# A change to a kernel

A Trainium2 kernel in raw Bass. Each change is traced through the code before it is run; then its result is given, and at the end why.

## The inputs

From the reference program:

~~~python
D_MODEL = 1024
BATCH = 1
SEQ = 512
DEPTH = 1
CTX_LEN = 256
GRID_W = 64
RET_HEADS = 8
RET_DK = 64
RET_DV = 64
QK_WIDTH = RET_HEADS * RET_DK
RET_WIDTH = RET_HEADS * RET_DV
RET_CHUNK = 128
ROPE_PAIRS_PER_AXIS = RET_DK // 4
ROPE_BASE = 10000.0
FNET_GROUPS = 4
FNET_GROUP_DIM = 128
FNET_WIDTH = FNET_GROUPS * FNET_GROUP_DIM
MIX_WIDTH = RET_WIDTH + FNET_WIDTH
Q_OFF = 0
K_OFF = Q_OFF + QK_WIDTH
V_OFF = K_OFF + QK_WIDTH
G_OFF = V_OFF + RET_WIDTH
F_OFF = G_OFF + RET_WIDTH
IN_WIDTH = F_OFF + FNET_WIDTH
PEER_HEADS = 8
PEER_D_KEY = 256
PEER_N_KEYS = 128
PEER_N_EXPERTS = PEER_N_KEYS * PEER_N_KEYS
PEER_TOPK = 16
PEER_BLOCK = 128
N_MOD = 6
EPS = 1e-6
kernel_name = 'hybrid_retention_fnet_peer_dit_layer'
_drawn_inputs = setup_inputs
def setup_inputs(seed: int = 0) -> dict:
    key = jax.random.key(seed)
    ks = jax.random.split(key, 24)
    f32 = jnp.float32
    def nrm(k, shape, scale):
        return jax.random.normal(k, shape, f32) * scale
    def gain(k, shape):
        return 1.0 + 0.05 * jax.random.normal(k, shape, f32)
    base_decay = -(5.0 + jnp.arange(RET_HEADS, dtype=f32)) * np.float32(np.log(2.0))
    return {
        'x': nrm(ks[0], (BATCH, SEQ, D_MODEL), 1.0),
        'c': nrm(ks[1], (BATCH, D_MODEL), 1.0),
        'ctx': nrm(ks[2], (BATCH, CTX_LEN, D_MODEL), 1.0),
        'c_ctx': nrm(ks[3], (D_MODEL,), 1.0),
        'w_ada': nrm(ks[4], (DEPTH, D_MODEL, N_MOD * D_MODEL), 0.5 * D_MODEL ** -0.5),
        'b_ada': nrm(ks[5], (DEPTH, N_MOD * D_MODEL), 0.01),
        'norm_pre_mix': gain(ks[6], (DEPTH, D_MODEL)),
        'norm_post_mix': gain(ks[7], (DEPTH, D_MODEL)),
        'w_in': nrm(ks[8], (DEPTH, D_MODEL, IN_WIDTH), D_MODEL ** -0.5),
        'ret_decay_fwd': base_decay[None, :] + nrm(ks[9], (DEPTH, RET_HEADS), 0.05),
        'ret_decay_bwd': base_decay[None, :] + nrm(ks[10], (DEPTH, RET_HEADS), 0.05),
        'ret_norm_gain': gain(ks[11], (DEPTH, RET_WIDTH)),
        'w_out': nrm(ks[12], (DEPTH, MIX_WIDTH, D_MODEL), MIX_WIDTH ** -0.5),
        'norm_pre_ffn': gain(ks[13], (DEPTH, D_MODEL)),
        'norm_post_ffn': gain(ks[14], (DEPTH, D_MODEL)),
        'peer_w_query': nrm(ks[15], (DEPTH, D_MODEL, PEER_HEADS * PEER_D_KEY), D_MODEL ** -0.5),
        'peer_sub_keys_1': nrm(ks[16], (DEPTH, PEER_N_KEYS, PEER_D_KEY // 2), (PEER_D_KEY // 2) ** -0.5),
        'peer_sub_keys_2': nrm(ks[17], (DEPTH, PEER_N_KEYS, PEER_D_KEY // 2), (PEER_D_KEY // 2) ** -0.5),
        'peer_u': nrm(ks[18], (DEPTH, PEER_N_EXPERTS, D_MODEL), D_MODEL ** -0.5),
        'peer_v': nrm(ks[19], (DEPTH, PEER_N_EXPERTS, D_MODEL), D_MODEL ** -0.5),
    }
def setup_inputs(seed=0):
    import zlib
    import numpy as np
    out = dict(_drawn_inputs(seed))
    spreads = {}
    factors = {'norm_post_ffn': 3.984}
    for name, (base, spread) in spreads.items():
        noise = np.random.default_rng([zlib.crc32(name.encode()), seed]).standard_normal(out[name].shape)
        drawn = base * np.exp(spread * noise) if base else spread * noise
        out[name] = jnp.asarray(drawn.astype(out[name].dtype))
    for name, factor in factors.items():
        out[name] = (out[name] * factor).astype(out[name].dtype)
    return out
~~~

## The kernel

This version passes the check below. Parts that the changes do not touch are left out, as marked.

~~~python
from contextlib import ExitStack
import math
import numpy as np
import concourse.bass as bass
from concourse import mybir
F32 = mybir.dt.float32
F32R = mybir.dt.float32r
U32 = mybir.dt.uint32
F16 = mybir.dt.float16
ALU = mybir.AluOpType
ACT = mybir.ActivationFunctionType
AX = mybir.AxisListType.X
P = 128
D = 1024
KC = D // P
N = 512
TB = N // P
NCTX = 256
CB = NCTX // P
GRID_W = 64
HEADS = 8
# ... lines 22 to 29 left out
PICKS = PH * TOPK
KEYS = 128
EB = 128
# ... lines 33 to 42 stand in the diff
X_BANKS = (2, 3, 4, 5, 6, 7, 2, 3)
X_EARLY = 6
ACT_COLUMNS = (2, 4, 6)
# ... lines 46 to 67 left out
G_EARLY = 9
# ... lines 69 to 99 left out
def gathers_at():
# ... lines 101 to 103 left out
    first = []
# ... lines 105 to 109 left out
C_C, C_BADA, C_NPM, C_NPF, C_POST, C_RET, C_DECP, C_DECH, C_END = 0, 16, 64, 72, 80, 96, 100, 108, 124
ROPE_KINDS = 6
# ... lines 112 to 117 left out
def plan_units():
    units = []
    for piece in (1, 2, 4, 0, 3):
        units += [("in", piece * W512, j) for j in range(4)]
# ... lines 122 to 128 stand in the diff
    es = ExitStack()
    with es:
        def sem(name):
            return es.enter_context(nc.semaphore(name))
        base = 16896
        K = 1024
        rA = base
        rC = rA + 32 * K
        rH = rC + 16 * K
        rD = rH + 8 * K
        rE = rD + 16 * K
        rJ = rE + 32 * K
        rF = rJ + 16 * K
        rG = rF + 16 * K
        rB = rG + 16 * K
        rI = rB + 16 * K
        rS = rI + 16 * K
        small_at = [rS]
        def at(name, offset, shape, dt=F32):
            return nc.alloc_sbuf_tensor_at(name, [P] + shape, dt, offset=offset)
        def small(name, shape, dt=F32):
            size = 4 * int(np.prod(shape))
            t = at(name, small_at[0], shape, dt)
            small_at[0] += -(-size // 64) * 64
            assert small_at[0] <= 229344
            return t
        hT_hi = at("hT_hi", rA, [KC, N], F32R)
        hT_lo = at("hT_lo", rA + 16 * K, [KC, N], F32R)
        q_dec = at("q_dec", rF, [2, 2, N])
        dec_rows = at("dec_rows", rJ + 12 * K, [PAIRS, 2, P])
        ck_w = [at("ck_w_fwd", rB + 12 * K, [CB, W512]), at("ck_w_bwd", rJ + 8 * K, [CB, W512])]
        k_w = [at("k_w_fwd", rB, [TB - 1, W512]), at("k_w_bwd", rB + 6 * K, [TB - 1, W512])]
        state = [at("state_fwd", rE + 16 * K, [TB, PAIRS, P]), at("state_bwd", rE + 24 * K, [TB, PAIRS, P])]
        xs = at("xs", rC, [TB, D])
        tab_raw = at("tab_raw", rC, [T_END])
# ... lines 164 to 177 stand in the diff
        cxT = at("cxT", rB + 8 * K, [KC, NCTX])
        gate = at("gate", rH, [TB, W512])
        gg_mix = at("gg_mix", rA + 24 * K, [D])
        gg_last = at("gg_last", rH + 4 * K, [D])
        raw = at("raw", rD, [RAW, D])
# ... lines 183 to 185 left out
        rows = [at(f"rows{i}", row_at[i], [D]) for i in range(G_EARLY)]
# ... lines 187 to 195 left out
        cx = at("cx", rJ + 8 * K, [CB, D])
# ... lines 197 to 211 left out
        cT_hi = at("cT_hi", rB, [KC, NCTX], F32R)
        cT_lo = at("cT_lo", rB + 8 * K, [KC, NCTX], F32R)
# ... lines 214 to 236 left out
        grp_g = at("grp_g", rF, [BUFS, GRP, ND])
        grp_w = at("grp_w", rF + 24 * K, [BUFS, CHUNKS, GRP, CHUNK])
        x2_back = at("x2_back", rI, [TB, D])
        fin = at("fin", rA, [TB, D])
        fin_sq = at("fin_sq", rD, [D])
        colp = small("colp", [C_END])
# ... lines 243 to 256 stand in the diff
        lg = small("lg", [24])
        lgt = small("lgt", [6, 24])
        ck_pos = small("ck_pos", [2, CB])
        ck_dec = small("ck_dec", [2, CB, HEADS])
        delta = small("delta", [P])
        r_fwd = small("r_fwd", [P])
# ... lines 263 to 268 left out
        row_start = small("row_start", [TOPK])
        low_bits = small("low_bits", [1], U32)
        cp = small("cp", [PICKS], U32)
        sm = small("sm", [TB * PH])
        ids = small("ids", [PICKS], U32)
        sp_w = small("sp_w", [PICKS])
# ... lines 275 to 304 stand in the diff
        qk_tr, qk_taken = sem("qk_tr"), sem("qk_taken")
        dft1_done, y_r, y_l, dft2_done, four_r, four_l = (
            sem("dft1_done"), sem("y_r"), sem("y_l"), sem("dft2_done"), sem("four_r"), sem("four_l"))
# ... lines 308 to 341 left out
        def unit_src(n):
            kind, c0, j = units[n]
            src = dram_k[kind].rearrange("(c p) n -> p c n", p=P)
# ... lines 345 to 370 left out
        @block.sync
        def _(sp):
            def load_unit(n):
# ... lines 374 to 384 stand in the diff
                    sp.wait_ge(dft2_done, GROUPS)
                    sp.dma_start(x2[:], x.rearrange("(b p) d -> p b d", p=P)).then_inc(x_again, 16)
                if n == RAW:
                    sp.dma_start(rope_sb[:], rope).then_inc(tail_in, 16)
                    sp.dma_start(keys_sb[:], keys).then_inc(tail_in, 16)
                load_unit(n)
            sp.wait_ge(xn_done, 10)
            sp.dma_start(x2_dram.rearrange("(b p) d -> p b d", p=P), x2[:]).then_inc(x2_out, 16)
            def load_u(b):
                if b >= U_RING:
                    sp.wait_ge(u_lo, b - U_RING + 1)
# ... lines 396 to 443 left out
        def _(pool):
# ... lines 445 to 465 left out
            pool.memset(row_start[:, 0:1], 0.0).then_inc(iotas, 1)
            for i0, i1, at0, width in ((1, 4, 16, 8), (4, 8, 40, 4), (8, 16, 56, 1)):
# ... lines 468 to 475 stand in the diff
                pool.dma_start(part_w[u % PART_RING][:], w_ada[kc * P:(kc + 1) * P, (2 + g) * D:(3 + g) * D],
                               ).then_inc(part_in[u % PART_RING], 16)
# ... lines 478 to 480 left out
            def rest(b):
                pool.wait_ge(u_hi, b + 1)
                pool.tensor_tensor(ws_lo[b % 2][:], blk_raw[b % U_RING][:], ws_hi[b % 2][:].bitcast(F32),
                                   ALU.subtract).then_inc(u_lo, 1)
# ... lines 485 to 503 left out
        def _(act):
            act.dma_start(colp[:], cols).then_inc(cols_in, 16)
            act.dma_start(ident[:], ident_in).then_inc(ident_ld, 16)
            act.wait_ge(cols_in, 16)
# ... lines 508 to 560 stand in the diff
                    act.wait_ge(*unit_used(s - 2))
                elif s >= SPLIT:
                    act.wait_ge(*unit_used(s - SPLIT))
                act.activation(ws_hi[slot(s)][:], raw[:, n % RAW, :], ACT.Copy).then_inc(split_hi, 1)
            def take_piece(p):
# ... lines 566 to 568 left out
                for tb in (2, 3, 0, 1) if p == 2 else range(TB):
                    src = ps[:, x_banks[p][tb], :]
                    dst = [k_sb[:, tb, :], v_sb[:, tb, :], (low if tb < 2 else up_hi)[:, tb % 2, :], q_sb[:, tb, :]][p]
                    act.activation(dst, src, ACT.Copy).then_inc(proj_taken, 1)
                for cb in range(CB if p < 2 else 0):
# ... lines 574 to 597 stand in the diff
                    act.activation(lgt[:, 0, :], colp[:, C_DECP:C_END], ACT.Exp).then_inc(lg_act, 1)
                if p == 1:
# ... lines 600 to 602 left out
                    act.activation(tab_hi[:], tab_raw[:], ACT.Copy).then_inc(dft_r, 1)
                if p == 3:
# ... lines 605 to 609 left out
                    act.wait_ge(part_done, parts)
# ... lines 611 to 625 left out
            def round_y(g):
                for t in range(2):
# ... lines 628 to 630 left out
                    act.activation(y_hi[:, g % 2, t, 0:FT], ps[:, 2 * g + t, 0:FT], ACT.Copy).then_inc(y_r, 1)
            def round_four(g):
                act.wait_ge(dft2_done, g + 1)
                act.activation(four_hi[:, g, 0:HALF], ps[:, 2 * g, 0:HALF], ACT.Copy)
                act.activation(four_hi[:, g, HALF:N], ps[:, 2 * g, N - 1:HALF - 1:-1], ACT.Copy).then_inc(four_r, 1)
# ... lines 636 to 638 left out
            round_y(2)
            round_four(1)
# ... lines 641 to 647 stand in the diff
                act.activation(ret_sq[:, c2 % 2, :], ps[:, 2 * c2 + 1, :], ACT.Square).then_inc(rsq_done, 1)
            def root_ret(c2):
                act.wait_ge(rms_done, c2 + 1)
                act.activation(ret_rs[:, c2, :], ret_rs[:, c2, :], ACT.Sqrt).then_inc(rrt_done, 1)
            def round_ret(c2):
                act.wait_ge(mixr_done, c2 + 1)
                act.activation(ret_hi[:, c2, :], mix_r[:, c2, :], ACT.Copy).then_inc(ret_r, 1)
            def take_gain(i):
                act.wait_ge(gg_sum, i + 1)
                act.activation((gg_last if i // 2 else gg_mix)[:, i % 2 * 512:i % 2 * 512 + 512], ps[:, GAIN_BANKS[i], :],
# ... lines 658 to 672 stand in the diff
            round_ret(0)
            round_ret(1)
            round_unit(23)
# ... lines 676 to 680 left out
            def square_y(tb, h):
# ... lines 682 to 684 left out
                act.activation(junk2[:, 0, 0:512], ps[:, 2 * tb + h, :], ACT.Square,
                               accum_out=ss[:, 2 * tb + h:2 * tb + h + 1]).then_inc(ysq_done, 1)
# ... lines 687 to 689 left out
            def square_x(tb):
                for h in range(2):
# ... lines 692 to 694 left out
                    act.activation(junk2[:, 1, 0:512], x2[:, tb, h * 512:h * 512 + 512], ACT.Square,
                                   accum_out=ss[:, 8 + 2 * tb + h:9 + 2 * tb + h]).then_inc(xsq_done, 1)
            def root_x(tb):
                act.wait_ge(xms_done, tb + 1)
                act.activation(rs[:, 4 + tb:5 + tb], rs[:, 4 + tb:5 + tb], ACT.Sqrt, scale=1.0 / D).then_inc(xrt_done, 1)
            for tb in range(TB):
# ... lines 701 to 703 left out
                if tb >= 2:
                    round_unit(26 + tb)
                square_x(tb)
                root_x(tb)
            take_gain(2)
            take_gain(3)
# ... lines 710 to 716 stand in the diff
                    last.then_inc(full_hi, 1)
                else:
                    act.wait_ge(full_done, full_count(m))
                    act.activation(hT_hi[:, m, :], full2[:, m, :], ACT.Copy).then_inc(full_hi, 1)
            def take_q(m):
# ... lines 722 to 724 left out
                act.activation(q_t[:, m % 2, :], ps[:, Q_BANKS[m % 2], :], ACT.Copy).then_inc(q_taken, 1)
# ... lines 726 to 756 left out
            def take_w(q):
# ... lines 758 to 761 left out
                for r in range(2):
                    t0 = TOK_STEP * k + 4 * r
                    src = ps[:, 2 + r, :].rearrange("p (t b) -> p b t", t=4)
# ... lines 765 to 800 left out
            for b in range(EB):
# ... lines 802 to 806 left out
                if b % GRP == 0 and b // GRP + BUFS - 1 < GROUPS_V:
                    if b // GRP + BUFS - 1 == GROUPS_V - 1:
                        for half in range(2):
                            act.wait_ge(g_out[half], 16 * (EB // 2))
                    load_group(b // GRP + BUFS - 1)
            act.wait_ge(v_lo, EB)
            for i, tb in enumerate(FIN_ORDER):
                for h in range(2):
# ... lines 815 to 819 left out
                    act.activation(fin_sq[:, 0:512], ps[:, 2 * tb + h, :], ACT.Square,
                                   accum_out=ss[:, 2 * tb + h:2 * tb + h + 1]).then_inc(ysq_done, 1)
                act.wait_ge(yms_done, TB + i + 1)
# ... lines 823 to 840 stand in the diff
                dve.reciprocal(rs[:, first:first + count], rs[:, first:first + count]).then_inc(rs_done, 1)
                dve.wait_ge(rs_done, i + 1)
# ... lines 843 to 908 stand in the diff
                    dve.wait_ge(part_in[u % PART_RING], 16 * (u // PART_RING + 1))
                    if kc == 0:
                        dve.tensor_scalar(part_acc[g][:], part_w[u % PART_RING][:], csil[:, kc, 0:1], None,
                                          ALU.mult).then_inc(part_done, 1)
                    else:
# ... lines 914 to 926 stand in the diff
                    s = tb % 2
                    src = t[:, tb, :].rearrange("p (h a r) -> p h a r", h=HEADS, a=2)
                    one = rope_tmp[:, s, 0, :].rearrange("p (h a r) -> p h a r", h=HEADS, a=2)
                    two = rope_tmp[:, s, 1, :].rearrange("p (h a r) -> p h a r", h=HEADS, a=2)
                    def table(k):
                        return rope_sb[:, tb, kind + k, :].unsqueeze(1).broadcast_to([P, HEADS, 32])
# ... lines 933 to 936 left out
                    for a in range(2):
                        dve.tensor_tensor(one[:, :, a, :], src[:, :, a, :], table(0), ALU.mult).then_inc(rope_step, 1)
                        dve.tensor_tensor(two[:, :, a, :], src[:, :, 1 - a, :], table(1 + a), ALU.mult).then_inc(rope_step, 1)
                    dve.wait_ge(rope_step, rsteps[0] + 4)
                    dve.tensor_tensor(t[:, tb, :], rope_tmp[:, s, 0, :], rope_tmp[:, s, 1, :], ALU.add).then_inc(rope_step, 1)
# ... lines 942 to 1169 left out
            for tb in range(TB):
# ... lines 1171 to 1176 left out
                dve.reciprocal(rs[:, tb:tb + 1], rs[:, tb:tb + 1]).then_inc(yrs_done, 1)
                dve.wait_ge(yrs_done, tb + 1)
                dve.wait_ge(y_scaled, 2 * tb + 2)
                for h in range(2):
                    part = slice(h * 512, h * 512 + 512)
                    dve.scalar_tensor_tensor(x2[:, tb, part], out_tmp[:, tb, part], rs[:, tb:tb + 1], x2[:, tb, part],
                                             ALU.mult, ALU.add).then_inc(x2_done, 1)
                if tb >= 2:
                    rest_unit(26 + tb)
                sum_x(tb)
# ... lines 1187 to 1193 stand in the diff
                    rest_unit(30)
                if m:
                    rest_of(hT_lo[:, m - 1, :], full2[:, m - 1, :], hT_hi[:, m - 1, :], 2 * KC + m - 1)
# ... lines 1197 to 1239 left out
            def search(tb, k, between):
                if tb not in TOP_ORDER[0:2]:
                    best_keys((tb,), (k,), [(h, a) for h in range(PH) for a in range(2)], between)
                first, second = tv[k][:, 0, :, :], tv[k][:, 1, :, :]
# ... lines 1244 to 1385 left out
            for i, tb in enumerate(FIN_ORDER):
# ... lines 1387 to 1393 left out
                dve.scalar_tensor_tensor(rs[:, tb:tb + 1], ss[:, 2 * tb:2 * tb + 1], D * EPS, ss[:, 2 * tb + 1:2 * tb + 2],
                                         ALU.add, ALU.add).then_inc(yms_done, 1)
                gained(1)
                dve.wait_ge(yrt_done, TB + i + 1)
                dve.reciprocal(rs[:, tb:tb + 1], rs[:, tb:tb + 1]).then_inc(yrs_done, 1)
                dve.wait_ge(yrs_done, TB + i + 1)
                dve.wait_ge(y_scaled, 2 * TB + 2 * i + 2)
                for h in range(2):
                    part = slice(h * 512, h * 512 + 512)
                    dve.scalar_tensor_tensor(fin[:, tb, part], fin[:, tb, part], rs[:, tb:tb + 1], x2_back[:, tb, part],
                                             ALU.mult, ALU.add).then_inc(fin_done, 1)
        @block.tensor
        def _(pe):
            def split_mm(o, lh, ll, rh, rl, start, stop):
                pe.matmul(o, lh, rh, start=start, stop=False, skip_group_check=True)
                pe.matmul(o, lh, rl, start=False, stop=False, skip_group_check=True)
                return pe.matmul(o, ll, rh, start=False, stop=stop, skip_group_check=True)
# ... lines 1411 to 1472 stand in the diff
                return hi, lo
            def transpose_pair(m):
                if m >= 4:
                    pe.wait_ge(qk_taken, m - 3)
                for tb in range(TB):
                    src = (k_sb if m < 4 else q_sb)[:, tb, (m % 4) * P:(m % 4 + 1) * P]
                    last = pe.transpose(ps[:, m % 4, tb * P:(tb + 1) * P], src, ident[:])
                last.then_inc(qk_tr, 1)
            def sum_parts(first, last):
                if first == 0:
                    pe.wait_ge(part_done, parts)
# ... lines 1484 to 1518 left out
            for p in range(n_proj):
                for j in range(4):
                    s = 4 * p + j
                    pe.wait_ge(split_lo, s + 1)
                    if p == 4 and j in (1, 2):
                        states(j - 1)
# ... lines 1525 to 1538 stand in the diff
                        if p == 4 and j == 0 and r == 0:
                            pe.wait_ge(mod2_step, 1)
# ... lines 1541 to 1564 left out
            def dft1(g):
                col = slice(g * P, (g + 1) * P)
                for t in range(2):
                    bank = 2 * g + t
# ... lines 1569 to 1614 left out
            def outputs(c2):
                bank = ps[:, 2 * c2 + 1, :]
                pe.wait_ge(qd_done, 2 * c2 + 2)
                pe.wait_ge(st_taken, 4 * TB)
                for d in range(2):
                    for c in range(TB):
                        tok = slice(c * P, (c + 1) * P)
                        pe.matmul(bank[:, tok], state[d][:, c if d == 0 else TB - 1 - c, c2, :],
                                  q_dec[:, c2 % 2, d, tok], start=d == 0 and c == 0, stop=False,
                                  skip_group_check=True)
# ... lines 1625 to 1663 left out
            def out_part(s, tb, start, stop):
                half, j = OUT_UNITS[s - 20]
                hi, lo = unit_k(s)
# ... lines 1667 to 1719 left out
            def query_part(m, kc):
                s = 28 + m
                hi = ws_hi[slot(s)][:].rearrange("p (c n) -> p c n", c=KC)
                lo = ws_lo[slot(s)][:].rearrange("p (c n) -> p c n", c=KC)
# ... lines 1724 to 1752 left out
            def products(b, p, free):
# ... lines 1754 to 1756 left out
                hi = ws_hi[p][:].rearrange("p (c n) -> p c n", c=KC)
                lo = ws_lo[p][:].rearrange("p (c n) -> p c n", c=KC)
# ... lines 1759 to 1828 left out
def tables():
    rows = N // GRID_W
# ... lines 1831 to 1838 left out
    rope = np.ascontiguousarray(kinds.reshape(TB, P, ROPE_KINDS, 32).transpose(1, 0, 2, 3))
# ... lines 1840 to 1846 left out
    small = np.concatenate([np.cos(a), -np.sin(a), np.sin(a)], axis=1) / 256.0
# ... lines 1848 to 1853 left out
    fourier = np.concatenate([big, small, perm[0], perm[1], odd], axis=1)
    return rope, np.ascontiguousarray(fourier.astype(f)), np.eye(P, dtype=f)
def layout(x, c, ctx, c_ctx, w_ada, b_ada, norm_pre_mix, norm_post_mix, w_in, ret_decay_fwd, ret_decay_bwd,
# ... lines 1857 to 1861 left out
    dec = np.stack([np.asarray(ret_decay_fwd)[0], np.asarray(ret_decay_bwd)[0]])
    dec_pairs = np.repeat(dec.reshape(2, PAIRS, 2).transpose(2, 0, 1).reshape(2, 2 * PAIRS), DH, axis=0)
    dec_heads = np.broadcast_to(dec.reshape(1, 2 * HEADS), (P, 2 * HEADS))
    cols = np.concatenate([cc, col(b_ada[0], 6 * KC), col(norm_pre_mix[0], KC), col(norm_pre_ffn[0], KC),
                           col(norm_post_mix[0], KC), col(norm_post_ffn[0], KC), col(ret_norm_gain[0], PAIRS), dec_pairs,
# ... lines 1867 to 1874 stand in the diff
def kernel(**inputs):
    import concourse.bacc as bacc
    from concourse.bass_utils import run_bass_kernel_spmd
    nc = bacc.Bacc("TRN2", target_bir_lowering=False, num_devices=1)
    arrays = {n: np.ascontiguousarray(a) for n, a in layout(**inputs).items()}
# ... lines 1880 to 1887 left out
~~~

## The check

Each version is built for the chip and then run in the instruction-level simulator with its race detector on. The run must end, and the outputs must be finite and agree with the reference within bounds. A version can fail by a data race, a semaphore race, a deadlock, NaN or inf, wrong values, a read of memory that it has not written, or a refusal by the build. The simulator fills memory that was never written with NaN and refuses most reads of bytes that still belong to an earlier tile. The race detector takes semaphore waits and drains, with what follows from them, as order. Queue order serves between TensorE's matmuls and transposes, except in the row-tile case below; on another engine it does not order a compute instruction's write after an earlier compute instruction's read, whatever the distance. It also counts as data races, when nothing orders them, two engines on one PSUM bank and 32-partition quadrant, reads included; two matmuls from different row tiles of one tiling mode into one bank and quadrant; and two Pool instructions in which different Q7 cores both read or both write the same 16 partitions, the cores being counted from each operand's start partition. A wait on an engine's compute instruction covers its earlier compute instructions. Most reads of SBUF or PSUM bytes last written under another tensor's name are refused, padding included.

## Change 1, to the kernel above

~~~diff
--- before.py
+++ after.py
@@ -33,10 +33,7 @@
 NEG = -3.0e38
 RAW = 4
 SPLIT = 4
-ADA_WHOLE = 2
-ADA_HALVES = 2
-WARM = 12
-KEEP = 2
+WARM = 9
 PART_RING = 4
 OUT_UNITS = ((0, 2), (0, 3), (1, 2), (1, 3), (0, 0), (0, 1), (1, 0), (1, 1))
 Q_BANKS = (0, 1)
@@ -122,7 +119,7 @@
     units += [("out", half * W512, j) for half, j in OUT_UNITS]
     units += [("q", c * P, 0) for c in range(2 * PH)]
     return units
-def build(nc, x, ctxt, cols, w_ada, w_in, w_out, w_q, keys, u_t, u_nat, v_nat, rope, fourier, ident_in,
+def build(nc, x, ctxt, cols, ada_mix, w_ada, w_in, w_out, w_q, keys, u_t, u_nat, v_nat, rope, fourier, ident_in,
           out, g_dram, w_dram, x2_dram):
     units = plan_units()
     n_units = len(units)
@@ -164,14 +161,10 @@
         tab_lo = at("tab_lo", rC, [T_END], F32R)
         tab_hi = at("tab_hi", rC + 8 * K, [T_END], F32R)
         x2 = at("x2", rC, [TB, D])
-        ada_w = [at(f"ada_w{k}", rE + 8 * K * k if k < 4 else rF + 8 * K * (k - 4), [2 * D]) for k in range(KC)]
-        ada_hi = [None] * ADA_WHOLE + [at(f"ada_hi{i + ADA_WHOLE}", (rA, rA + 8 * K, rB, rH, rJ, rA)[i], [2 * D], F32R)
-                                       for i in range(KC - ADA_WHOLE)]
-        ada_lo = [None] * ADA_WHOLE + [at(f"ada_lo{k}", rE + 8 * K * k if k < 4 else rF + 8 * K * (k - 4), [2 * D], F32R)
-                                       for k in range(ADA_WHOLE, KC)]
-        mod_rows = at("mod_rows", rI, [2 * D])
-        junk_x = at("junk_x", rA + 16 * K, [D])
-        part_w = [at(f"part_w{i}", (rJ + 8 * K, rJ + 12 * K, rI + 8 * K, rI + 12 * K)[i], [D]) for i in range(PART_RING)]
+        ada_at = (rF, rF + 8 * K, rG, rG + 8 * K, rJ, rI + 8 * K, rI, rH)
+        ada_w = [at(f"ada_w{kc}", ada_at[kc], [KC, 2, P]) for kc in range(KC)]
+        junk_x = at("junk_x", rA + 12 * K, [D])
+        part_w = [at(f"part_w{i}", (rI + 8 * K, rI + 12 * K, rJ + 8 * K, rJ + 12 * K)[i], [D]) for i in range(PART_RING)]
         part_acc = [at(f"part_acc{g}", (rH if g < 2 else rF) + 4 * K * (g % 2), [D]) for g in range(4)]
         diag = [at("diag0", rG + 8 * K, [D]), at("diag1", rB + 8 * K, [D])]
         xT = at("xT", rA + 16 * K, [KC, N])
@@ -243,14 +236,12 @@
         ident = small("ident", [P])
         rope_sb = small("rope_sb", [TB, ROPE_KINDS, 32])
         csil = small("csil", [KC, 4])
-        csil_r = small("csil_r", [KC, 4], F32R)
         ones = small("ones", [P])
         mod2 = small("mod2", [4, KC])
         mod2_a = small("mod2_a", [KC])
         keys_sb = small("keys_sb", [2, KEYS])
         mod_a = small("mod_a", [KC, 2])
         mod_b = small("mod_b", [2 * KC, 2])
-        mod_t = small("mod_t", [2 * KC, 2])
         ss = small("ss", [16])
         rs = small("rs", [8])
         blocks = small("blocks", [P])
@@ -275,30 +266,30 @@
         sp_act = small("sp_act", [PICKS])
         sp_coef = small("sp_coef", [PICKS])
         guard = small("guard", [1])
-        junk = at("junk", rJ + 4 * K, [D])
+        junk = at("junk", rA + 8 * K, [D])
         full2 = at("full2", rI, [KC, N])
         junk2 = at("junk2", rB, [2, D])
         ps = es.enter_context(nc.psum_tensor("ps", [P, 8, 512], F32))
         y_banks = ps[:].rearrange("p (t h) n -> p t (h n)", h=2)
         wide = y_banks[:, TB - 1, :]
+        ada_sums = [ps[:, 5 if kc == 1 else 7, NCTX:NCTX + 4].rearrange("p (s t) -> p s t", s=2) for kc in range(KC)]
         eq = ps[:, 2:6, :].rearrange("p b n -> p (b n)").rearrange("p (h k a) -> p h k a", h=PH, k=TOPK)
-        cols_in, ident_ld, x_in, cx_in = sem("cols_in"), sem("ident_ld"), sem("x_in"), sem("cx_in")
+        cols_in, ident_ld, cx_in = sem("cols_in"), sem("ident_ld"), sem("cx_in")
+        x_in = [sem(f"x_in{tb}") for tb in range(TB)]
         tail_in, dft_in, x_again = sem("tail_in"), sem("dft_in"), sem("x_again")
         ada_in = [sem(f"ada_in{k}") for k in range(KC)]
         part_in = [sem(f"part_in{i}") for i in range(PART_RING)]
         raw_in = [sem(f"raw_in{i}") for i in range(RAW)]
-        ada_r, ada_l = sem("ada_r"), sem("ada_l")
         ada_used, split_hi, split_lo, split_used = (
             sem("ada_used"), sem("split_hi"), sem("split_lo"), sem("split_used"))
         iotas, silu_done, lg_step = sem("iotas"), sem("silu_done"), sem("lg_step")
-        ada_done, rows_out, modc_done, part_done = sem("ada_done"), sem("rows_out"), sem("modc_done"), sem("part_done")
+        part_done = sem("part_done")
         mod2_sum, mod2_step, diag_done, gg_sum = sem("mod2_sum"), sem("mod2_step"), sem("diag_done"), sem("gg_sum")
-        xt_taken, ct_taken = sem("xt_taken"), sem("ct_taken")
         lg_act = sem("lg_act")
         mod_step = sem("mod_step")
         sq_done, ms_done, rt_done, rs_done = sem("sq_done"), sem("ms_done"), sem("rt_done"), sem("rs_done")
         xn_done = sem("xn_done")
-        tr_done, full_done, full_hi, full_lo = sem("tr_done"), sem("full_done"), sem("full_hi"), sem("full_lo")
+        tr_done, ctr_done, full_done, full_hi, full_lo = sem("tr_done"), sem("ctr_done"), sem("full_done"), sem("full_hi"), sem("full_lo")
         proj_taken, f_rest, rope_step = sem("proj_taken"), sem("f_rest"), sem("rope_step")
         turned = sem("turned")
         dft_r, dft_l = sem("dft_r"), sem("dft_l")
@@ -374,11 +365,19 @@
                 if n >= RAW:
                     sp.wait_ge(split_lo, n - RAW + 1)
                 sp.dma_start(unit_dst(n), unit_src(n)).then_inc(raw_in[n % RAW], 16)
-            sp.dma_start(xs[:], x.rearrange("(b p) d -> p b d", p=P)).then_inc(x_in, 16)
+            def load_ada(kc):
+                sp.dma_start(ada_w[kc][:], ada_mix[kc:kc + 1, :, :].rearrange("a p n -> p (a n)")).then_inc(ada_in[kc], 16)
+            for tb in range(TB):
+                sp.dma_start(xs[:, tb, :], x[tb * P:(tb + 1) * P, :]).then_inc(x_in[tb], 16)
+            load_ada(0)
+            load_unit(0)
             sp.dma_start(cx[:], ctxt.rearrange("(b p) d -> p b d", p=P)).then_inc(cx_in, 16)
-            for kc in range(KC):
-                sp.dma_start(ada_w[kc][:], w_ada[kc * P:(kc + 1) * P, 0:2 * D]).then_inc(ada_in[kc], 16)
-            for n in range(n_units):
+            for j in range(1, RAW):
+                load_ada(2 * j - 1)
+                load_ada(2 * j)
+                load_unit(j)
+            load_ada(KC - 1)
+            for n in range(RAW, n_units):
                 if n == 8:
                     sp.dma_start(tab_raw[:], fourier).then_inc(dft_in, 16)
                 if n == 20 + RAW:
@@ -468,8 +467,10 @@
                 pool.iota(row_start[:, i0:i1], [[width, i1 - i0]], base=at0, channel_multiplier=0,
                           allow_small_or_imprecise_dtypes=True).then_inc(iotas, 1)
             pool.iota(low_bits[:], [[0, 1]], base=15, channel_multiplier=0).then_inc(iotas, 1)
-            pool.wait_ge(tr_done, 2 * KC)
+            pool.wait_ge(ada_used, 6)
             for u in range(parts):
+                if u == 2:
+                    pool.wait_ge(ctr_done, KC)
                 if u >= PART_RING:
                     pool.wait_ge(part_done, u - PART_RING + 1)
                 g, kc = divmod(u, KC)
@@ -508,53 +509,23 @@
             act.wait_ge(iotas, 1)
             act.activation(csil[:, :, 0:2], colp[:, C_C:C_BADA].rearrange("p (c t) -> p c t", t=2),
                            ACT.Silu).then_inc(silu_done, 1)
-            act.wait_ge(silu_done, 1)
-            act.activation(csil_r[:, :, 0:2], csil[:, :, 0:2], ACT.Copy).then_inc(silu_done, 1)
-            def squares(srcs, first):
-                for m, (src, bank) in enumerate(srcs):
-                    if first + m:
-                        act.wait_ge(sq_done, first + m)
-                    act.activation(junk[:], src, ACT.Square, accum_out=ss[:, bank:bank + 1]).then_inc(sq_done, 1)
             act.activation(guard[:], csil[:, 0, 2:3], ACT.Sqrt)
-            act.wait_ge(x_in, 16)
-            squares([(xs[:, tb, :], tb) for tb in range(2)], 0)
+            def square(src, bank, done):
+                if done:
+                    act.wait_ge(sq_done, done)
+                act.activation(junk[:], src, ACT.Square, accum_out=ss[:, bank:bank + 1]).then_inc(sq_done, 1)
+            act.wait_ge(x_in[0], 16)
+            square(xs[:, 0, :], 0, 0)
+            act.wait_ge(x_in[2], 16)
+            square(xs[:, 2, :], 2, 1)
             act.wait_ge(ms_done, 3)
             act.activation(rs[:, 0:TB], ss[:, 0:TB], ACT.Sqrt).then_inc(rt_done, 1)
-            act.wait_ge(cx_in, 16)
-            squares([(cx[:, tb, :], TB + tb) for tb in range(CB)], 2)
-            act.wait_ge(ms_done, 4)
-            act.activation(rs[:, TB:TB + CB], ss[:, TB:TB + CB], ACT.Sqrt).then_inc(rt_done, 1)
             def round_full(src, dst, m):
                 act.wait_ge(full_done, m + 1)
                 act.activation(dst, src, ACT.Copy).then_inc(full_hi, 1)
-            def take_x(kc):
-                act.wait_ge(tr_done, 2 * kc + 1)
-                act.activation(xT[:, kc, :], ps[:, 4 + 2 * kc % 4, :], ACT.Copy).then_inc(xt_taken, 1)
-            def round_ada(kc, cols=slice(0, 2 * D)):
-                act.wait_ge(ada_in[kc], 16)
-                if kc == KC - 1:
-                    act.wait_ge(ada_used, ADA_WHOLE + 1)
-                act.activation(ada_hi[kc][:, cols], ada_w[kc][:, cols], ACT.Copy).then_inc(ada_r, 1)
-            take_x(0)
-            take_x(1)
-            round_ada(2)
-            take_x(2)
-            take_x(3)
-            round_ada(3)
-            round_ada(4)
-            take_x(4)
-            take_x(5)
-            round_ada(5)
-            round_ada(6)
-            take_x(6)
-            take_x(7)
-            for half in range(ADA_HALVES):
-                round_ada(KC - 1, slice(half * D, half * D + D))
             def round_unit(n):
                 s = n
                 raw_ready(act, n)
-                if s < SPLIT:
-                    act.wait_ge(ada_used, s + 1)
                 if 20 <= s < 20 + SPLIT:
                     act.wait_ge(ret_done, 2 if s == 20 else PAIRS)
                 elif s in (18, 19):
@@ -574,24 +545,31 @@
                     src = ps[:, c_banks[p][cb], :]
                     act.activation([ck_sb, cv_sb][p][:, cb, :], src, ACT.Copy,
                                    scale=[DH ** -0.5, 1.0][p]).then_inc(proj_taken, 1)
+            def round_column(kc, context):
+                if context:
+                    round_full(cxT[:, kc, :], cT_hi[:, kc, :], 2 * kc + 1)
+                else:
+                    round_full(xT[:, kc, :], hT_hi[:, kc, :], 2 * kc)
             round_unit(0)
-            act.wait_ge(ada_used, KC)
-            act.activation(mod_rows[0:4, 0:D], ps[0:4, 0:2, :].rearrange("p a n -> p (a n)"),
-                           ACT.Copy).then_inc(rows_out, 1)
-            act.wait_ge(ada_done, 1)
-            act.activation(mod_rows[0:4, D:3 * 512], ps[0:4, 2, :], ACT.Copy).then_inc(rows_out, 1)
+            round_column(0, False)
+            act.wait_ge(cx_in, 16)
+            square(cx[:, 0, :], TB, 2)
+            act.wait_ge(ms_done, 5)
+            act.activation(rs[:, TB:TB + CB], ss[:, TB:TB + CB], ACT.Sqrt).then_inc(rt_done, 1)
+            for kc in range(KC):
+                round_column(kc, True)
+                if kc + 1 < KC:
+                    round_column(kc + 1, False)
+                if kc % 2 == 0 and kc < KC - 2:
+                    round_unit(kc // 2 + 1)
             for p in range(n_proj):
                 for j in range(4):
                     if p == n_proj - 1 and j == 2:
                         act.wait_ge(expo_done, HEADS)
                         act.activation(mask[:], mask[:], ACT.Exp).then_inc(mask_done, 1)
                         take_piece(p - 1)
-                    if p or j:
+                    if p:
                         round_unit(4 * p + j)
-                    if p == 0:
-                        for kc in range(2 * j, 2 * j + 2):
-                            round_full(xT[:, kc, :], hT_hi[:, kc, :], 2 * kc)
-                            round_full(cxT[:, kc, :], cT_hi[:, kc, :], 2 * kc + 1)
                 if 0 < p < n_proj - 1:
                     take_piece(p - 1)
                 if p == 0:
@@ -641,7 +619,7 @@
             round_y(3)
             round_four(2)
             round_four(3)
-            def square(c2):
+            def square_ret(c2):
                 act.wait_ge(ret_done, c2 + 1)
                 if c2 >= 2:
                     act.wait_ge(rsum_done, c2 - 1)
@@ -658,15 +636,15 @@
                                ACT.Copy).then_inc(gg_step, 1)
             act.wait_ge(dft1_done, 8)
             take_gain(0)
-            square(0)
+            square_ret(0)
             root_ret(0)
-            square(1)
+            square_ret(1)
             round_unit(20)
             root_ret(1)
-            square(2)
+            square_ret(2)
             take_gain(1)
             root_ret(2)
-            square(3)
+            square_ret(3)
             round_unit(21)
             round_unit(22)
             root_ret(3)
@@ -710,7 +688,7 @@
             round_unit(30)
             for m in range(KC):
                 if m in ACT_COLUMNS:
-                    act.wait_ge(tr_done, 2 * KC + m + 1)
+                    act.wait_ge(tr_done, KC + m + 1)
                     for dst in (full2[:, m, :], hT_hi[:, m, :]):
                         last = act.activation(dst, ps[:, X_BANKS[m], :], ACT.Identity, bias=mod2[:, 1, m:m + 1],
                                               scale=mod2_a[:, m:m + 1])
@@ -823,18 +801,15 @@
                 act.activation(rs[:, tb:tb + 1], rs[:, tb:tb + 1], ACT.Sqrt, scale=1.0 / D).then_inc(yrt_done, 1)
         @block.vector
         def _(dve):
-            dve.wait_ge(silu_done, 2)
-            dve.tensor_tensor(csil_r[:, :, 2:4], csil[:, :, 0:2], csil_r[:, :, 0:2].bitcast(F32),
-                              ALU.subtract).then_inc(silu_done, 1)
-            dve.wait_ge(x_in, 16)
-            for tb in (2, 3):
-                if tb == 3:
-                    dve.wait_ge(ms_done, 1)
-                dve.tensor_tensor_reduce(junk_x[:], xs[:, tb, :], xs[:, tb, :], 1.0, 0.0, ALU.mult, ALU.add,
-                                         ss[:, tb:tb + 1]).then_inc(ms_done, 1)
-            def scaled(i, t, first, count):
-                dve.wait_ge(sq_done, 2 * i + 2)
-                dve.wait_ge(ms_done, 2 + i)
+            dve.wait_ge(silu_done, 1)
+            def square(src, bank, done):
+                if done:
+                    dve.wait_ge(ms_done, done)
+                dve.tensor_tensor_reduce(junk_x[:], src, src, 1.0, 0.0, ALU.mult, ALU.add,
+                                         ss[:, bank:bank + 1]).then_inc(ms_done, 1)
+            def scaled(i, t, first, count, by_act, by_dve):
+                dve.wait_ge(sq_done, by_act)
+                dve.wait_ge(ms_done, by_dve)
                 dve.tensor_scalar(ss[:, first:first + count], ss[:, first:first + count], 1.0 / D, EPS, ALU.mult,
                                   ALU.add).then_inc(ms_done, 1)
                 dve.wait_ge(rt_done, i + 1)
@@ -843,66 +818,40 @@
                 for tb in range(count):
                     dve.tensor_scalar(t[:, tb, :], t[:, tb, :], rs[:, first + tb:first + tb + 1], None,
                                       ALU.mult).then_inc(xn_done, 1)
-            scaled(0, xs, 0, TB)
-            scaled(1, cx, TB, CB)
+            dve.wait_ge(x_in[1], 16)
+            square(xs[:, 1, :], 1, 0)
+            dve.wait_ge(x_in[3], 16)
+            square(xs[:, 3, :], 3, 1)
+            scaled(0, xs, 0, TB, 2, 2)
             steps = [0]
             def lgs(ins):
                 steps[0] += 1
                 ins.then_inc(lg_step, 1)
                 dve.wait_ge(lg_step, steps[0])
-            def modulation(bank, bada, gain):
-                rows = ps[:, bank, 0:8 * KC].rearrange("p (c t) -> p c t", t=4)
-                bias = colp[:, bada:bada + 2 * KC].unsqueeze(2).broadcast_to([P, 2 * KC, 2])
-                dve.tensor_tensor(mod_t[:], rows[:, :, 0:2], bias, ALU.add).then_inc(mod_step, 1)
-                dve.wait_ge(mod_step, 1)
-                dve.tensor_tensor(mod_b[:], rows[:, :, 2:4], mod_t[:], ALU.add).then_inc(mod_step, 1)
-                dve.wait_ge(mod_step, 2)
-                dve.scalar_tensor_tensor(mod_a[:], mod_b[:, KC:2 * KC, :], 1.0,
-                                         colp[:, gain:gain + KC].unsqueeze(2).broadcast_to([P, KC, 2]),
-                                         ALU.add, ALU.mult).then_inc(mod_step, 1)
-                dve.wait_ge(mod_step, 3)
-            def take_context(kc):
-                dve.wait_ge(tr_done, 2 * kc + 2)
-                dve.tensor_copy(cxT[:, kc, :], ps[:, 4 + (2 * kc + 1) % 4, 0:NCTX]).then_inc(ct_taken, 1)
-            def rest_ada(kc, half=0, cols=slice(0, 2 * D)):
-                dve.wait_ge(ada_r, kc - ADA_WHOLE + 1 + half)
-                dve.tensor_tensor(ada_lo[kc][:, cols], ada_w[kc][:, cols], ada_hi[kc][:, cols].bitcast(F32),
-                                  ALU.subtract).then_inc(ada_l, 1)
-            for kc in range(4):
-                take_context(kc)
-            rest_ada(2)
-            rest_ada(3)
-            take_context(4)
-            take_context(5)
-            for kc in range(4, KC - 1):
-                rest_ada(kc)
-            for half in range(ADA_HALVES):
-                rest_ada(KC - 1, half, slice(half * D, half * D + D))
-            take_context(6)
-            take_context(7)
-            dve.wait_ge(ada_done, 1)
-            dve.wait_ge(rows_out, 1)
-            dve.tensor_copy(mod_rows[0:4, 3 * 512:2 * D], ps[0:4, 3, :]).then_inc(rows_out, 1)
             def rest_unit(n):
                 dve.wait_ge(split_hi, n + 1)
                 dve.tensor_tensor(ws_lo[slot(n)][:], raw[:, n % RAW, :], ws_hi[slot(n)][:].bitcast(F32),
                                   ALU.subtract).then_inc(split_lo, 1)
-            rest_unit(0)
-            dve.wait_ge(modc_done, 1)
-            modulation(4, C_BADA, C_NPM)
+            def modulation(kc):
+                dve.wait_ge(ada_used, kc + 1)
+                dve.tensor_tensor(mod_b[:, kc::KC, :], ada_sums[kc],
+                                  colp[:, C_BADA + kc:C_BADA + 2 * KC:KC].unsqueeze(2).broadcast_to([P, 2, 2]),
+                                  ALU.add).then_inc(mod_step, 1)
+                dve.wait_ge(mod_step, 2 * kc + 1)
+                dve.tensor_scalar(mod_a[:, kc, :], mod_b[:, KC + kc, :], 1.0, colp[:, C_NPM + kc:C_NPM + kc + 1], ALU.add,
+                                  ALU.mult).then_inc(mod_step, 1)
+                dve.wait_ge(mod_step, 2 * kc + 2)
+            def modulated(kc, context):
+                t, src = ((xT, ps[:, 6, :]), (cxT, ps[:, 7, 0:NCTX]))[context]
+                dve.wait_ge((tr_done, ctr_done)[context], kc + 1)
+                dve.tensor_scalar(t[:, kc, :], src, mod_a[:, kc, context:context + 1], mod_b[:, kc, context:context + 1],
+                                  ALU.mult, ALU.add).then_inc(full_done, 1)
             def rest_of(dst, src, hi, m):
                 dve.wait_ge(full_hi, m + 1)
                 dve.tensor_tensor(dst, src, hi.bitcast(F32), ALU.subtract).then_inc(full_lo, 1)
-            def modulated(kc):
-                for m, t in ((2 * kc, xT), (2 * kc + 1, cxT)):
-                    if kc == 0:
-                        dve.wait_ge(xt_taken, KC)
-                        dve.wait_ge(ct_taken, KC)
-                    dve.tensor_scalar(t[:, kc, :], t[:, kc, :], mod_a[:, kc, m % 2:m % 2 + 1],
-                                      mod_b[:, kc, m % 2:m % 2 + 1], ALU.mult, ALU.add).then_inc(full_done, 1)
-            def modulated_rest(kc):
-                for m, t, hi, lo in ((2 * kc, xT, hT_hi, hT_lo), (2 * kc + 1, cxT, cT_hi, cT_lo)):
-                    rest_of(lo[:, kc, :], t[:, kc, :], hi[:, kc, :], m)
+            def modulated_rest(kc, context):
+                t, hi, lo = ((xT, hT_hi, hT_lo), (cxT, cT_hi, cT_lo))[context]
+                rest_of(lo[:, kc, :], t[:, kc, :], hi[:, kc, :], 2 * kc + context)
             def add_parts(i):
                 for u in part_group(i):
                     g, kc = divmod(u, KC)
@@ -914,13 +863,22 @@
                         dve.wait_ge(part_done, u)
                         dve.scalar_tensor_tensor(part_acc[g][:], part_w[u % PART_RING][:], csil[:, kc, 0:1],
                                                  part_acc[g][:], ALU.mult, ALU.add).then_inc(part_done, 1)
-            for j in range(4):
-                modulated(2 * j)
-                modulated_rest(2 * j)
-                modulated(2 * j + 1)
-                modulated_rest(2 * j + 1)
-                if j < 3:
-                    rest_unit(j + 1)
+            modulation(0)
+            modulated(0, 0)
+            rest_unit(0)
+            modulated_rest(0, 0)
+            dve.wait_ge(cx_in, 16)
+            square(cx[:, 1, :], TB + 1, 3)
+            scaled(1, cx, TB, CB, 3, 4)
+            for kc in range(KC):
+                modulated(kc, 1)
+                modulated_rest(kc, 1)
+                if kc + 1 < KC:
+                    modulation(kc + 1)
+                    modulated(kc + 1, 0)
+                    modulated_rest(kc + 1, 0)
+                if kc % 2 == 0 and kc < KC - 2:
+                    rest_unit(kc // 2 + 1)
             rsteps = [0]
             def rope(t, kind, tbs):
                 for tb in tbs:
@@ -1187,7 +1145,7 @@
             scaled_x(TB - 1)
             for m in range(KC + 1):
                 if m < KC and m not in ACT_COLUMNS:
-                    dve.wait_ge(tr_done, 2 * KC + m + 1)
+                    dve.wait_ge(tr_done, KC + m + 1)
                     dve.tensor_scalar(full2[:, m, :], ps[:, X_BANKS[m], :], mod2_a[:, m:m + 1], mod2[:, 1, m:m + 1],
                                       ALU.mult, ALU.add).then_inc(full_done, 1)
                 if m == 3:
@@ -1411,62 +1369,30 @@
             def keep_busy(count):
                 for _ in range(count):
                     pe.matmul(ps[:, 7, :], ones[:], ones[:, 0:1].broadcast_to([P, 512]), start=True, stop=True)
-            def ada_chunk(kc):
+            def ada_products(kc):
                 pe.wait_ge(ada_in[kc], 16)
-                for n in range(4):
-                    last = pe.matmul(ps[0:4, n, :], csil[:, kc, :], ada_w[kc][:, n * 512:(n + 1) * 512],
-                                     start=kc == 0, stop=False, skip_group_check=True)
+                if kc >= 2:
+                    pe.wait_ge(full_done, 2 * kc)
+                for s in range(2):
+                    for k in range(KC):
+                        last = pe.matmul(ada_sums[kc][:, s, :], ada_w[kc][:, k, s, :], csil[:, k, 0:2], start=k == 0,
+                                         stop=k == KC - 1, skip_group_check=True)
                 last.then_inc(ada_used, 1)
-            def ada_split(kc):
-                halves = ADA_HALVES if kc == KC - 1 else 1
-                for half in range(halves):
-                    cols = range(half * 4 // halves, (half + 1) * 4 // halves)
-                    pe.wait_ge(ada_r, kc - ADA_WHOLE + 1 + half)
-                    for n in cols:
-                        pe.matmul(ps[0:4, n, :], csil_r[:, kc, :], ada_hi[kc][:, n * 512:(n + 1) * 512], start=False,
-                                  stop=False, skip_group_check=True)
-                    pe.wait_ge(ada_l, kc - ADA_WHOLE + 1 + half)
-                    for n in cols:
-                        last = pe.matmul(ps[0:4, n, :], csil_r[:, kc, :], ada_lo[kc][:, n * 512:(n + 1) * 512],
-                                         start=False, stop=kc == KC - 1, skip_group_check=True)
-                    if half < halves - 1:
-                        last.then_inc(ada_used, 1)
-                last.then_inc(ada_used if kc < KC - 1 else ada_done, 1)
-            def transposed(kc):
-                for m in (2 * kc, 2 * kc + 1):
-                    if m < 2:
-                        pe.wait_ge(xn_done, (TB, TB + CB)[m])
-                    if m >= 4:
-                        pe.wait_ge(ct_taken if m % 2 else xt_taken, kc - 1)
-                    for tb in range(CB if m % 2 else TB):
-                        src = (cx if m % 2 else xs)[:, tb, kc * P:(kc + 1) * P]
-                        last = pe.transpose(ps[:, 4 + m % 4, tb * P:(tb + 1) * P], src, ident[:])
-                    last.then_inc(tr_done, 1)
+            def transposed(kc, context):
+                if kc:
+                    pe.wait_ge(full_done, 2 * kc - 1 + 2 * context)
+                else:
+                    pe.wait_ge(xn_done, (TB, TB + CB)[context])
+                for tb in range(CB if context else TB):
+                    src = (cx if context else xs)[:, tb, kc * P:(kc + 1) * P]
+                    last = pe.transpose(ps[:, 6 + context, tb * P:(tb + 1) * P], src, ident[:])
+                last.then_inc((tr_done, ctr_done)[context], 1)
             pe.wait_ge(iotas, 2)
             keep_busy(WARM)
             pe.wait_ge(silu_done, 1)
-            ada_chunk(0)
+            ada_products(0)
             pe.wait_ge(ident_ld, 16)
-            for kc in range(4):
-                transposed(kc)
-            ada_chunk(1)
-            transposed(4)
-            transposed(5)
-            pe.wait_ge(silu_done, 3)
-            ada_split(2)
-            ada_split(3)
-            transposed(6)
-            transposed(7)
-            for kc in range(4, KC):
-                ada_split(kc)
-            pe.wait_ge(xt_taken, KC - 1)
-            for ch in range(2 * KC):
-                if ch % KC == 0:
-                    pe.wait_ge(rows_out, 1 if ch == 0 else 3)
-                last = pe.transpose(ps[:, 4, 4 * ch:4 * ch + 4], mod_rows[0:4, ch * P:(ch + 1) * P], ident[0:4, 0:4])
-            last.then_inc(modc_done, 1)
-            pe.wait_ge(ct_taken, KC)
-            keep_busy(KEEP)
+            transposed(0, 0)
             def unit_k(s):
                 hi = ws_hi[slot(s)][:].rearrange("p (c n) -> p c n", c=2)
                 lo = ws_lo[slot(s)][:].rearrange("p (c n) -> p c n", c=2)
@@ -1525,14 +1451,29 @@
                     hi, lo = unit_k(s)
                     rows_of = [(hT_hi, hT_lo, tb, x_banks[p][tb]) for tb in range(TB)]
                     rows_of += [(cT_hi, cT_lo, cb, c_banks[p][cb]) for cb in range(len(c_banks[p]))]
-                    for kk in range(2 if p == 0 else 0):
-                        kc = 2 * j + kk
-                        for r, (th, tl, tb, bank) in enumerate(rows_of):
-                            if r in (0, TB):
-                                pe.wait_ge(full_lo, 2 * kc + 1 + r // TB)
-                            last = split_mm(ps[:, bank, :], th[:, kc, tb * P:(tb + 1) * P],
-                                            tl[:, kc, tb * P:(tb + 1) * P], hi[:, kk, :], lo[:, kk, :], kc == 0,
-                                            kc == KC - 1)
+                    def row_product(kc, r):
+                        th, tl, tb, bank = rows_of[r]
+                        return split_mm(ps[:, bank, :], th[:, kc, tb * P:(tb + 1) * P], tl[:, kc, tb * P:(tb + 1) * P],
+                                        hi[:, kc % 2, :], lo[:, kc % 2, :], kc == 0, kc == KC - 1)
+                    for kc in range(2 * j, 2 * j + 2) if p == 0 else ():
+                        if kc:
+                            transposed(kc, 1)
+                            if kc + 1 < KC:
+                                transposed(kc + 1, 0)
+                        pe.wait_ge(full_lo, 2 * kc + 1)
+                        for r in range(TB):
+                            if kc and r == 2 and kc + 1 < KC:
+                                ada_products(kc + 1)
+                            row_product(kc, r)
+                        if kc == 0:
+                            transposed(1, 0)
+                            ada_products(1)
+                            transposed(0, 1)
+                        pe.wait_ge(full_lo, 2 * kc + 2)
+                        for r in range(TB, TB + CB):
+                            if kc == 0 and r == TB + 1:
+                                pe.wait_ge(mod_step, 3)
+                            last = row_product(kc, r)
                     for r, (th, tl, tb, bank) in enumerate(rows_of if p else ()):
                         if j == 0 and bank_free[p][r]:
                             pe.wait_ge(proj_taken, bank_free[p][r])
@@ -1867,8 +1808,10 @@
                            dec_heads], axis=1)
     keys = np.stack([np.asarray(peer_sub_keys_1)[0].T, np.asarray(peer_sub_keys_2)[0].T], axis=1)
     u_t = np.asarray(peer_u)[0].reshape(EB, P, KC, P).transpose(0, 3, 2, 1).reshape(EB, P, D)
+    ada = np.asarray(w_ada)[0]
+    ada_mix = ada[:, 0:2 * D].reshape(KC, P, 2, KC, P).transpose(3, 1, 0, 2, 4).reshape(KC, P, 2 * D)
     rope, fourier, ident = tables()
-    return {"x": np.asarray(x)[0], "ctxt": np.asarray(ctx)[0], "cols": cols, "w_ada": np.asarray(w_ada)[0],
+    return {"x": np.asarray(x)[0], "ctxt": np.asarray(ctx)[0], "cols": cols, "ada_mix": ada_mix, "w_ada": ada,
             "w_in": np.asarray(w_in)[0], "w_out": np.asarray(w_out)[0],
             "w_q": np.asarray(peer_w_query)[0], "keys": keys, "u_t": u_t, "u_nat": np.asarray(peer_u)[0], "v_nat": np.asarray(peer_v)[0],
             "rope": rope, "fourier": fourier, "ident_in": ident}
~~~

### Trace

1. Hunks in order.
 - Constants: `ADA_*` and `KEEP` go, `WARM = 9`.
 - `build` gains `ada_mix`.
 - Layout: `ada_w` becomes eight 8 KiB tiles at rF, rF+8K, rG, rG+8K, rJ, rI+8K, rI, rH. `junk_x` moves to rA+12K, `part_w` is permuted, and `mod_rows`, `ada_hi` and `ada_lo` go.
 - Smalls: `csil_r` and `mod_t` go. `junk` moves to rA+8K, and `ada_sums` sits in bank 5 or 7 at columns 256:260.
 - Semaphores: `x_in` becomes four, `ctr_done` is new, and the xt/ct/rows/ada_r/ada_l ones go.
 - SP: x in four DMAs, ada tiles between units 0..3, then the loop from `RAW`.
 - Pool: waits `ada_used` 6, and `ctr_done` 8 at u == 2.
 - ACT, DVE and PE: pre-mix rebuilt column by column, modulation read straight from PSUM banks 6 and 7. `tr_done` later counts from KC.
 - Host: `ada_mix` is laid out.

2. Does `ada_mix` hold the right weights? The reshape gives (k_in, p, s, kc_out, n), and `transpose(3, 1, 0, 2, 4)` gives (kc_out, p, k_in, s, n). `ada_w[kc][:, k, s, :]` is then a 128x128 stationary with `csil[:, k, 0:2]` moving, output [P, 2]. `mod_b[:, kc::KC, :]` takes s = 0 at kc and s = 1 at KC+kc, and the bias slice has two entries with step KC. The values agree. The DMA pairs a [P, 8, 2, 128] tile with a [P, 2048] source, equal in count; whether the builder objects is not shown.

3. Statistics. ACT squares xs 0 and 2 (sq_done 1, 2), DVE squares xs 1 and 3 (ms_done 1, 2). `scaled(0, xs, 0, TB, 2, 2)` waits both and raises ms_done to 3, which ACT awaits before Sqrt. DVE's in-place scaling of xs 0 and 2 is covered by sq_done 2, which lies behind ACT's x_in waits. For the context, ACT makes sq_done 3 and DVE ms_done 4, then `scaled(1, cx, TB, CB, 3, 4)` makes 5, which ACT awaits. The counts match.

4. `junk` is at rA+8K (hT_hi columns 4, 5) and `junk_x` at rA+12K (columns 6, 7). ACT writes hT_hi 4..7 only after `act.wait_ge(ms_done, 5)`, which implies sq_done 3 and ms_done 4. Closed. xT starts at rA+16K and is clear of both.

5. Bank 7. `ada_products(0)` writes it, and `modulation(0)` reads it after ada_used 1. `transposed(0, 1)` waits xn_done 6, which DVE reaches after that read. At kc = 1, `transposed(1, 1)` waits full_done 3, past the bank 7 read at 2. `ada_products(2)` waits full_done 4, the (1, 1) read. `transposed(2, 1)` waits full_done 5, after `modulation(2)`. The last trip repeats this: `ada_products(7)` waits 14, `transposed(7, 1)` waits 15. The order holds.

6. Bank 5 holds only `ada_sums[1]`. If the context rows of piece 0 use it (`c_banks` is left out), `pe.wait_ge(mod_step, 3)` before r == TB+1 puts that product after DVE's read. Bank 6: `transposed(1, 0)` waits full_done 1, `transposed(2, 0)` waits 3, `transposed(7, 0)` waits 13. Each follows the preceding x column's read. On has_written: the second `start` in bank 7 clears only bits of sums that are complete, and the Trainium skill's PSUM page says data stays.

7. Could the engines lock? PE at s = 0 runs kc 0 and 1. DVE's kc = 0 trip needs ctr_done 1, ada_used 2 and tr_done 2, all issued in PE's kc = 0. It then does `rest_unit(1)`, so split_lo 2 lets PE into s = 1. PE's kc = 2 issues `transposed(3, 0)` and `ada_products(3)`, so DVE reaches `rest_unit(2)`. For kc = 4 the same gives `rest_unit(3)` and split_lo 4. ACT takes columns and units in DVE's order. No cycle.

8. Part tiles. part_w0 and part_w1 lie on ada_w5, covered by ada_used 6. part_w2 and part_w3 lie on cx, covered by ctr_done 8 at u == 2. part_acc0/1 on rH lie on ada_w7, and DVE has passed ada_used 8 in `modulation(7)`. The removed `ada_used` waits in `round_unit` protected ada tiles in rE; none is there now.

9. Who else writes where a source stays live longer? xs is at rC, 16 KiB, and so is `tab_raw`. SP issues `sp.dma_start(tab_raw[:], fourier)` at n == 8 with no wait of its own. Its only gate is `sp.wait_ge(split_lo, n - RAW + 1)` from `load_unit(7)`: split_lo 4. Before the change, `rest_unit(3)` came behind `xt_taken` KC, so every transpose of xs was over.

10. Now split_lo 4 is `rest_unit(3)`, at the end of DVE's kc = 4 trip. DVE has by then run `modulated(5, 0)`, that is tr_done 6 and full_done 11. PE still has `transposed(6, 0)`, waiting full_done 11, and `transposed(7, 0)`, waiting full_done 2*7-1 = 13. The 13th is `modulated(6, 0)`, which DVE issues in its kc = 5 trip, after `rest_unit(3)`. ACT's `round_unit(3)` likewise follows `round_column(5, False)`. So the last read of xs comes after the event that releases the DMA, and nothing makes the DMA wait for it.

11. Do the bytes meet? `transposed(7, 0)` reads xs[:, 0, 896:1024], bytes 3584..4095 of rC, and in block 1 bytes 7680..8191. `T_END` is left out. `tab_hi` is placed 8 KiB above `tab_lo`, and the table joins big, small (three blocks), two permutations and odd, so it very likely exceeds 896 columns. The block 0 read then lies inside the DMA's destination. The earlier ring loads give no help: completion of raw DMAs is not awaited by SP, and none of them depends on tr_done 8.

12. Weighing: steps 2 to 8 find the counts, banks and part tiles sound, apart from the DMA shape pairing left unproved. The fault is the Fourier table DMA into rC, unordered against PE's transposes of xs columns 6 and 7, on every schedule in the detector's terms. If the table landed early the values would also be wrong, but the race is expected to be reported first. The forecast is a data race in SBUF.

Verdict before the run: it fails with a data race (chance of passing: 7 in 100).

### Result

The version failed with a data race.

~~~text
RaceCondition: Single-core race (core 0)
WRITE(tab_raw_60) without proper synchronization with prior op READ(xs_59) which is PE instruction #232, but this WRITE is only synchronized with PE instructions through #217. The current op is SDMA packets on HWDGE queue of SP (qSPDynamicHW) engines 0,1,2,3,4,5,6,7,8,9,10,11,12,13,14,15 (#23 on engine 0).
Prior Instruction I-8226 :  PE Matmult wait:S[full_done]>=11 out=[dt.float32@ps_set+3072:[[4096, 128], [1, 128]]] in=[dt.float32@ident_173_set:[[128, 128], [1, 128]], dt.float32@xs_59_set+768:[[4096, 128], [1, 128]]] start_tensor_calc=True stop_tensor_calc=True is_transpose=True tile_size=(128, 128) tile_position=(0, 0) 
Current Instruction I-239 :  SP DMACopy out=[dt.float32@tab_raw_60_set:[[1930, 128], [1, 1930]]] in=[dt.float32@fourier_set:[[1930, 128], [1, 1930]]] queue=qSPDynamicHW mode=Copy oob_is_err=True cce_op=AluOpType.bypass single_packet=False ant_dge_precooked=True  update:S[dft_in]+=16
~~~

## Trying a fix

Steps 9 to 11 found this fault. PE #232 is the first matmul of `transposed(6, 0)`: `full_done>=11`, bank 6, `xs` column 768. The `tab_raw` DMA is ordered only through PE #217. Its 1930 columns also reach column 7 of block 1. The write needs a wait for `tr_done` at `KC`.

~~~diff
--- before.py
+++ after.py
@@ -380,4 +380,5 @@
             for n in range(RAW, n_units):
                 if n == 8:
+                    sp.wait_ge(tr_done, KC)
                     sp.dma_start(tab_raw[:], fourier).then_inc(dft_in, 16)
                 if n == 20 + RAW:
~~~

The eighth `tr_done` sits on the last transpose of `transposed(7, 0)`, so all reads of `xs` precede the DMA. Units 0 to 7 are issued before the new wait, and PE reaches that transpose within unit 3, so no cycle arises. Later increments come from PE after the counted ones. The remaining risk is a second fault in left-out users of the moved tiles or banks; the traced parts look sound, so a pass is likely. Chance of passing: 83 in 100.

The patched version passed the check.

The patched version passed, and so the wait cures the fault in the simulator; it was not run on a chip. The eighth `tr_done` is the last x transpose, and one wait on it covers columns 6 and 7 alike. The wait gives up only an overlap: the table's DMA can no longer start before those transposes end. All of the change stays.

## Why change 1 failed

The deciding rule comes from the message: a write needs order after an earlier read of the same bytes, and a count that merely permits the read does not show it finished. Before the change, `dve.wait_ge(xt_taken, KC)` supplied that order. A chip is exposed too: the bytes really overlap, and by the Trainium skill's DMA page semaphore waits happen on the issuing sequencer, which here has none that covers these reads. Whether values go wrong there has not been tried.

The trace in hindsight. The forecast was right. Steps 9 and 10 decided it, and both hold on a recount: `load_unit(7)` waits `split_lo` 7-4+1 = 4, and DVE's kc = 4 trip ends at `full_done` 11, short of the 13 that `transposed(7, 0)` needs.

Step 11 rested on a guess for the left-out `T_END`. The message settles it at 1930 columns, so block 0 is wholly overwritten. Step 6 rested on the left-out `c_banks`, and step 8 on left-out slot addresses for the split units. The patched version, which adds only the wait, settles these for the simulator, together with the DMA shape doubt in step 2 and the absence of a cycle in step 7.

To carry over. When a change removes an intermediate copy or makes a stage work column by column, check every later write to the source's bytes, a DMA's included: the waits in front of it must still imply the last read, not merely those of the first columns.
